# A change to a kernel

A Trainium2 kernel in raw Bass. Each change is traced through the code before it is run; then its result is given, and at the end why.

## The inputs

From the reference program:

~~~python
D_MODEL = 1024
BATCH = 1
SEQ = 256
DEPTH = 2
DEC_BATCH = 8
DEC_SEQ = 1
PAST_LEN = 2048
PAGE_SIZE = 128
N_MIXERS = 2
N_A = (DEPTH + 1) // 2
N_B = DEPTH // 2
GDN_HEADS = 8
GDN_DK = 128
GDN_DV = 128
CONV_W = 4
GDN_CHUNK = 64
GDN_CONV_DIM = GDN_HEADS * (2 * GDN_DK + GDN_DV)
GDN_PROJ = GDN_CONV_DIM + GDN_HEADS * GDN_DV + 2 * GDN_HEADS
ATT_HEADS = 8
KV_HEADS = 4
GROUP = ATT_HEADS // KV_HEADS
HEAD_DIM = D_MODEL // ATT_HEADS
ROT_DIM = HEAD_DIM // 4
ROPE_THETA = 500000.0
MOBA_BLOCK = 256
MOBA_TOPK = 3
Q_CHUNK = 16
ATT_PROJ = (ATT_HEADS + 2 * KV_HEADS) * HEAD_DIM
D_FF = 3584
N_EXPERTS = 8
TOP_K = 2
EPS = 1e-6
kernel_name = "hybrid_gdn_moba_decode_step"
~~~

The reference program's inputs, by name, type and shape:

~~~text
x_prompt: float32 [1, 256, 1024]
x_sample: float32 [8, 1, 1024]
state_conv: float32 [1, 8, 3, 3072]
state_delta: float32 [1, 8, 8, 128, 128]
cache_k: float32 [1, 160, 128, 4, 128]
cache_v: float32 [1, 160, 128, 4, 128]
page_table: int32 [8, 16]
norm_mix: float32 [2, 1024]
norm_ffn: float32 [2, 1024]
norm_final: float32 [1024]
gdn_w_in: float32 [1, 1024, 4112]
gdn_conv_w: float32 [1, 4, 3072]
gdn_a_log: float32 [1, 8]
gdn_dt_bias: float32 [1, 8]
gdn_o_norm: float32 [1, 128]
gdn_w_out: float32 [1, 1024, 1024]
att_w_in: float32 [1, 1024, 2048]
att_w_out: float32 [1, 1024, 1024]
ffn_w_gate: float32 [1, 1024, 3584]
ffn_w_up: float32 [1, 1024, 3584]
ffn_w_down: float32 [1, 3584, 1024]
moe_router: float32 [1, 1024, 8]
moe_w_gate: float32 [1, 8, 1024, 3584]
moe_w_up: float32 [1, 8, 1024, 3584]
moe_w_down: float32 [1, 8, 3584, 1024]
~~~

## The kernel

This version passes the check below. Parts that the changes do not touch are left out, as marked.

~~~python
from contextlib import ExitStack
import numpy as np
import concourse.bass as bass
from concourse import mybir
F32 = mybir.dt.float32
F32R = mybir.dt.float32r
I32 = mybir.dt.int32
ALU = mybir.AluOpType
ACT = mybir.ActivationFunctionType
AX = mybir.AxisListType.X
P = 128
D = 1024
KT = D // P
NPR = 256
NS = 8
T = NPR + NS
# ... lines 17 to 27 left out
FT = 3584 // P
# ... lines 29 to 35 left out
POS0 = N_PAGES * PAGE
SCALE = DK ** -0.5
EPS = 1e-6
BIG = 1e30
SLOTS = 8
SLOT = 4096
# ... lines 42 to 50 stand in the diff
CHUNKS = C_AOUT + 2
CAP = 128
ROUNDS = -(-T // CAP)
N = 512
PIECE = 2048
GROUPS = FT * P // N
UP_PIECES = 4 * GROUPS
# ... lines 58 to 67 stand in the diff
CST = {}
_at = 0
for _name, _n in (("ident", P), ("ones", P), ("upper", P), ("causal", P), ("before", 64), ("eps", 2), ("slot_no", CAP)):
    CST[_name] = (_at, _n)
    _at += _n
CST_N = _at
PRM = {}
_at = 0
for _name, _n in (("gain", 5 * KT), ("o_gain", 1), ("conv_w", QKV * CONV_W), ("a_log", H), ("dt_bias", H),
                  ("router", KT * NE), ("w_small", KT * 2 * H)):
    PRM[_name] = (_at, _n)
    _at += _n
# ... lines 80 to 86 stand in the diff
            return ctx.enter_context(nc.sbuf_tensor(name, shape, dt))
# ... lines 88 to 94 stand in the diff
        raw = sb("raw", [P, 2, CONV_W - 1 + T])
        conv_last = sb("conv_last", [P, QKV, CONV_W - 1])
        conv_new = sb("conv_new", [P, QKV, NS])
# ... lines 98 to 108 stand in the diff
        xe_lo = sb("xe_lo", [P, KT, CAP], F32R)
        moe_scr = sb("moe_scr", [P, 7176])
        bank = [ctx.enter_context(nc.psum_tensor(f"bank{i}", [P, 512], F32))[:, :] for i in range(8)]
        def c_(name):
            a, n = CST[name]
            return cst[:, a:a + n]
# ... lines 115 to 118 left out
        before = c_("before").rearrange("p (i j) -> p i j", i=8)
# ... lines 120 to 125 left out
        def carve(base, at, *dims):
            n = int(np.prod(dims))
            v = base[:, at:at + n]
            if len(dims) == 2:
                v = v.rearrange("p (a b) -> p a b", b=dims[1])
            if len(dims) == 3:
                v = v.rearrange("p (a b c) -> p a b c", b=dims[1], c=dims[2])
            return v
        qkv = carve(scr, 0, QKV, T)
        zT = carve(scr, QKV * T, H, T)
        nrm = carve(scr, (QKV + H) * T, 2 * H, T)
        oT = carve(scr, (QKV + H) * T, H, T)
        osq = carve(scr, (QKV + 2 * H) * T, H, T)
        core = ring[:, 4:8, :].rearrange("p s n -> p (s n)")
        ktok = carve(core, 0, NI, P)
        vtok = carve(core, 2048, NI, P)
        coefT = carve(core, 4096, NI, P)
        attT = carve(core, 6144, NI, P)
        X = carve(core, 8192, NI, P)
        Z = carve(core, 10240, NI, P)
        Y = carve(core, 12288, NI, P)
        lmask = carve(core, 14336, LEVELS, P)
        decT = carve(core, 15232, 2, GRP * P)
# ... lines 149 to 153 left out
        kv_rows = carve(core, 14336, 2, P)[0:64]
        states = ring[:, 0:2, :].rearrange("p s n -> p (s n)").rearrange("p (i v) -> p i v", v=DK)
        sm_at = [0]
        def sm(*dims):
            v = carve(small, sm_at[0], *dims)
# ... lines 159 to 168 left out
        to_end = sm(CH, H)
        e_end = sm(CH, H)
        ge_s = sm(H)
        diag8 = sm(2, 64)
        row_b = sm(2, 64)
        sk = sm(64)
# ... lines 175 to 182 stand in the diff
        cosT, sinT = rope[0:ROT, ROT:ROT + T], rope[0:ROT, ROT + T:ROT + 2 * T]
        at = 16 * T + ROPE_N
        rot_t = carve(scr, at, T); at += T
        v_tok = carve(scr, at, CH * KVH, P); at += CH * KVH * P
        prob = scr[0:64, at:at + N_PAGES * PAGE]; at += N_PAGES * PAGE
        o_att = carve(scr, at, H, T); at += H * T
        pr_s = carve(scr, at, 2, 384); at += 768
        pr_T = carve(scr, at, 2, 384); at += 768
        a_small = scr[:, at:48 * T]
        pmax, psums, prec = a_small[:, 16:20], a_small[:, 20:24], a_small[:, 24:28]
        hflat = hT[:, :, :].rearrange("p k t -> p (k t)")
# ... lines 194 to 198 left out
        def stat(rows, *dims):
            v = carve(a_small, st[0], *dims)[0:rows]
# ... lines 201 to 208 left out
        assert st[0] <= 48 * T - at
        o8 = carve(scr, at - 1536, NS, DK)[0:8]
        o_wide = carve(scr, at - 512, KVH, DK)[0:8]
# ... lines 212 to 217 left out
        over = sm(1)
        at = 0
        htok = carve(moe_scr, at, 3, D); at += 3 * D
        pick = carve(moe_scr, at, 3, CAP); at += 3 * CAP
        pick_g = carve(moe_scr, at, 3, CAP); at += 3 * CAP
        spread = moe_scr[0:CAP, at:at + T]; at += T
        s_sil = carve(moe_scr, at, 2, N); at += 2 * N
        s_act = carve(moe_scr, at, 2, N); at += 2 * N
        ye = moe_scr[0:CAP, at:at + D]; at += D
        rcmp = carve(scr, 0, 3 * NE, NE)
        req = carve(scr, 192, 3 * NE, NE)
        rmax = carve(scr, 408, 3)
        ring_full = [sem(f"ring_full{s}") for s in range(SLOTS)]
        x_loaded, prm_loaded, lmask_loaded, rope_loaded = sem("x_loaded"), sem("prm_loaded"), sem("lmask_loaded"), sem("rope_loaded")
        table_loaded = sem("table_loaded")
        stored = sem("stored")
        states_stored = sem("states_stored")
        consts_set = sem("consts_set")
        squares, sum_sq, root, normed = sem("squares"), sem("sum_sq"), sem("root"), sem("normed")
        dve_link, act_link, pool_link = sem("dve_link"), sem("act_link"), sem("pool_link")
        proj, raw_ready, conv_done, z_ready = sem("proj"), sem("raw_ready"), sem("conv_done"), sem("z_ready")
        raw_saved, conv_s_done, silu_done, small_ready = sem("raw_saved"), sem("conv_s_done"), sem("silu_done"), sem("small_ready")
        qk_sq, qk_sum, qk_root, qk_normed = sem("qk_sq"), sem("qk_sum"), sem("qk_root"), sem("qk_normed")
        gates_a, gates_e, gates_done = sem("gates_a"), sem("gates_e"), sem("gates_done")
        cum_ps, cum_sb, cum_exp = sem("cum_ps"), sem("cum_sb"), sem("cum_exp")
        rowdec, arg_done, dec_exp, ecum_row, kk_ready, coef_done = (
            sem("rowdec"), sem("arg_done"), sem("dec_exp"), sem("ecum_row"), sem("kk_ready"), sem("coef_done"))
        turned, turned_sb = sem("turned"), sem("turned_sb")
        y_ps, y_sb, x_ps, z_ps, x_sb, z_sb = sem("y_ps"), sem("y_sb"), sem("x_ps"), sem("z_ps"), sem("x_sb"), sem("z_sb")
        kdec_done, q_dec_done = sem("kdec_done"), sem("q_dec_done")
        ks_ps, w_sb, u_ps, u_sb, s_ps, s_sb, o_ps, o_sb = (
            sem("ks_ps"), sem("w_sb"), sem("u_ps"), sem("u_sb"), sem("s_ps"), sem("s_sb"), sem("o_ps"), sem("o_sb"))
        core_done = sem("core_done")
        sdiag, srow_ps, sread_ps, sdecayed, su_done, st_ps, st_sb, sou, sout_ps, snew = (
            sem("sdiag"), sem("srow_ps"), sem("sread_ps"), sem("sdecayed"), sem("su_done"), sem("st_ps"), sem("st_sb"),
# ... lines 253 to 259 stand in the diff
            sem(n) for n in ("m_silu", "m_act", "act_turned", "aT_hi_set", "aT_lo_set", "xe_hi_set", "xe_lo_set"))
        pos_ps, over_set, h_turned, h_tok = sem("pos_ps"), sem("over_set"), sem("h_turned"), sem("h_tok")
        picked, gathered, ye_sb, spread_ps, spread_sb, comb, comb_added = (
            sem("picked"), sem("gathered"), sem("ye_sb"), sem("spread_ps"), sem("spread_sb"), sem("comb"), sem("comb_added"))
        aproj, aproj_sb, rot_ps, roped, v_ps, v_sb = sem("aproj"), sem("aproj_sb"), sem("rot_ps"), sem("roped"), sem("v_ps"), sem("v_sb")
        sc_ps, sc_max, sc_exp, p_sb, pT_ps, pT_sb, po_ps, po_sb = (
            sem("sc_ps"), sem("sc_max"), sem("sc_exp"), sem("p_sb"), sem("pT_ps"), sem("pT_sb"), sem("po_ps"), sem("po_sb"))
        q_wide_set, k_read, prod_done, lnew_ps, bias_done, pexp, diag_done, probT_ps, probT_sb, v_read, o8_done, o8_turned, od_done = (
            sem(n) for n in ("q_wide_set", "k_read", "prod_done", "lnew_ps", "bias_done", "pexp", "diag_done", "probT_ps",
                             "probT_sb", "v_read", "o8_done", "o8_turned", "od_done"))
        aout, aout_added = sem("aout"), sem("aout_added")
        r_ps, r_arg, r_exp, r_gate = sem("r_ps"), sem("r_arg"), sem("r_exp"), sem("r_gate")
        mm = nc.tensor.matmul
        def tile4(n):
            return ring[:, n % SLOTS, :].rearrange("p (c k m) -> p c k m", c=4, k=KT)
        def slot_free(eng, n):
            m = n - SLOTS
            if m < 0:
                return
            if m < C_STATE:
# ... lines 280 to 291 stand in the diff
                eng.wait_ge(k_read, m - C_K + 1)
            elif m < C_AOUT:
                eng.wait_ge(v_read, m - C_V + 1)
            else:
                eng.wait_ge(aout, 4 * (m - C_AOUT + 1))
        def load_pages(eng, n, pages):
            first, cache = (C_K, k_pages) if n < C_V else (C_V, v_pages)
            slot_free(eng, n)
            for page in pages:
                entry = (n - first) * PPC + page
                at_page = eng.value_load(table[0:1, entry:entry + 1], min_val=0, max_val=cache.shape[0] - 1)
                dst = ring[:, n % SLOTS, page * (SLOT // PPC):(page + 1) * (SLOT // PPC)]
                eng.dma_start(dst, cache[bass.ds(at_page, 1)].rearrange("a p n -> p (a n)"))\
                   .then_inc(ring_full[n % SLOTS], 16)
        C_BOTH = C_K + SLOTS
        block = ctx.enter_context(nc.Block())
        @block.sync
# ... lines 309 to 316 stand in the diff
            for n in range(2):
                load(C_STATE + n, state_in[n])
            for n in range(2):
# ... lines 320 to 329 stand in the diff
            for n in range(C_K, C_AOUT):
                load_pages(sp, n, range(0, PPC) if n < C_BOTH else range(0, PPC // 2))
            for n in range(2):
                load(C_AOUT + n, att_out_w[n])
            def load_expert(e, rnd, first=False):
                v = e + NE * rnd
                for p in range(PIECES):
                    if not first or p >= RAW:
                        sp.wait_ge(split_lo, v * PIECES + (p - RAW + 1))
                    else:
                        slot = p * PIECE // SLOT
                        last = max(n for n in range(CHUNKS) if n % SLOTS == slot)
                        sp.wait_ge(v_read, last - C_V + 1)
                    row = moe_w[e * PIECES + p] if first else \
                        moe_w[bass.ds(e * PIECES + p, 1)].rearrange("a p n -> p (a n)")
                    sp.dma_start(raw_w[:, p % RAW, :], row).then_inc(piece_full[p % RAW], 16)
            load_expert(0, 0, first=True)
            with sp.Fori(1, NE) as e:
                load_expert(e, 0)
            sp.wait_ge(over_set, 1)
            over_cap = sp.value_load(more[0:1, 0:1], min_val=0, max_val=1)
            with sp.If(over_cap == 1):
                for rnd in range(1, ROUNDS):
                    with sp.Fori(0, NE) as e:
                        load_expert(e, rnd)
            sp.wait_ge(stored, 16 * STORES)
        @block.tensor
        def _(pe):
            def arrived(n):
                pe.wait_ge(ring_full[n % SLOTS], full_value(n))
            def norm_sums(i):
                pe.wait_ge(squares, i + 1)
                for k in range(KT):
                    last = mm(bank[7][:, 0:T], ones, hT[:, k, :], start=(k == 0), stop=(k == KT - 1))
# ... lines 364 to 366 left out
            for c in range(QKV + H):
                if c % 4 == 0:
                    arrived(C_IN + c // 4)
# ... lines 370 to 374 left out
                for k in range(KT):
                    if c == 0:
                        pe.wait_ge(normed, k + 1)
                    last = mm(bank[c % 4][:, 0:T], tile4(C_IN + c // 4)[:, c % 4, k, :], hT[:, k, :],
                              start=(k == 0), stop=(k == KT - 1))
                last.then_inc(proj, 1)
            for i, (t0, n) in enumerate(TOK_TILES):
                for k in range(KT):
                    last = mm(bank[4][0:n, 16 * i:16 * i + 16], hT[:, k, t0:t0 + n], w_small[:, k, :],
# ... lines 384 to 408 left out
            for g in range(NG):
                if g == 0:
                    pe.wait_ge(qk_root, 2 * H)
                elif g < 3:
# ... lines 413 to 430 left out
            arrived(C_STATE)
            arrived(C_STATE + 1)
# ... lines 433 to 537 left out
            def out_projection(first, src, src_ready, done, added):
                for d in range(KT):
                    if d % 4 == 0:
                        arrived(first + d // 4)
                    if d >= 4:
                        pe.wait_ge(added, d - 3)
                    for h in range(H):
                        if d == 0:
                            src_ready(h)
                        last = mm(bank[4 + d % 4][:, 0:T], tile4(first + d // 4)[:, d % 4, h, :], src[:, h, :],
                                  start=(h == 0), stop=(h == H - 1))
                    last.then_inc(done, 1)
            def o_ready(h):
                pe.wait_ge(o_normed, h + 1)
                if h == 0:
# ... lines 553 to 583 stand in the diff
                pe.wait_ge(aproj_sb, c + 1)
                if c >= 2:
                    pe.wait_ge(roped, c - 1)
                mm(bank[4 + c % 2][0:ROT, 0:T], rot_p, aq[:, c, :], start=True, stop=True).then_inc(rot_ps, 1)
            for c in range(16):
                if c % 4 == 0:
                    arrived(C_AIN + c // 4)
                if c >= 4:
                    pe.wait_ge(aproj_sb, c - 3)
                for k in range(KT):
                    if c == 0:
                        pe.wait_ge(normed, 2 * KT + k + 1)
                    last = mm(bank[c % 4][:, 0:T], tile4(C_AIN + c // 4)[:, c % 4, k, :], hT[:, k, :],
# ... lines 597 to 642 left out
            for c in range(2 * NS):
                n, b = C_K + c, c // 2
                arrived(n)
                keys = ring[:, n % SLOTS, :].rearrange("p (q g h t) -> p q g h t", q=2, g=4, h=KVH)
# ... lines 647 to 663 left out
            for c in range(2 * NS):
                n, b = C_V + c, c // 2
                arrived(n)
# ... lines 667 to 670 left out
                for g in range(PPC):
                    page = (c % 2) * PPC + g
                    last = mm(bank[b % 4][0:8, :], prob_T[:, page, H * b:H * (b + 1)],
                              ring[:, n % SLOTS, 512 * g:512 * (g + 1)], start=(page == 0), stop=(page == N_PAGES - 1))
# ... lines 675 to 684 left out
            pe.wait_ge(normed, 4 * KT)
            for i, (t0, n) in enumerate(TOK_TILES):
                for k in range(KT):
                    last = mm(bank[0][0:n, NE * i:NE * i + NE], hT[:, k, t0:t0 + n], router[:, k, :],
# ... lines 689 to 699 left out
            for i, (t0, n) in enumerate(TOK_TILES):
                for half in range(2):
# ... lines 702 to 704 left out
                    for j in range(4):
                        last = nc.tensor.transpose(bank[2 + half][0:n, P * j:P * (j + 1)],
                                                   hT[:, 4 * half + j, t0:t0 + n], ident)
# ... lines 708 to 724 left out
            def split_mm(out, hi, lo, w_at, first, last):
                (buf, col) = w_at
                move_hi, move_lo = w_hi[:, buf, col:col + N], w_lo[:, buf, col:col + N]
                mm(out, hi, move_hi, start=first, stop=False)
                mm(out, hi, move_lo, start=False, stop=False)
                return mm(out, lo, move_hi, start=False, stop=last)
            def expert(v, first=False):
                for p in range(PIECES):
                    pe.wait_ge(split_lo, v * PIECES + (p + 1))
                    buf = p % SPLIT
                    if p < UP_PIECES:
                        j, up, half = p // 4, (p // 2) % 2, p % 2
                        out = bank[2 * up + j % 2]
                        if p == 0:
                            pe.wait_ge(xe_lo_set, v + 1)
                        if half == 0 and (not first or j >= 2):
                            pe.wait_ge(m_act if up else m_silu, v * GROUPS + (j - 1 if j >= 2 else 0))
# ... lines 742 to 744 left out
                    else:
                        if p == UP_PIECES:
                            pe.wait_ge(spread_sb, v + 1)
                        for i in range(F_PIECE):
# ... lines 749 to 751 left out
                            for half in range(2):
                                last = split_mm(bank[4 + half], aT_hi[:, f, :], aT_lo[:, f, :],
                                                (buf, D * i + N * half), f == 0, f == FT - 1)
                    last.then_inc(piece_used, 1)
                    if not first and 5 <= p < 5 + 2 * KT and p % 2 == 1:
# ... lines 757 to 766 left out
                    if p == 24:
                        if not first:
# ... lines 769 to 776 left out
            expert(0, first=True)
# ... lines 778 to 791 left out
        def _(act):
# ... lines 793 to 797 left out
            A = nc.scalar.activation
# ... lines 799 to 804 left out
            def norm_root(i):
                act.wait_ge(sum_sq, i + 1)
                A(rms, bank[7][:, 0:T], ACT.Sqrt, bias=eps, scale=1.0 / D).then_inc(root, 1)
            act.wait_ge(consts_set, 1)
            norm_root(0)
            act.wait_ge(normed, KT)
            for c in range(QKV + 1):
                if c < QKV:
# ... lines 813 to 816 left out
                    A(raw[:, c % 2, CONV_W - 1:], bank[c % 4][:, 0:T], ACT.Copy).then_inc(raw_ready, 1)
                if c >= 1:
                    act.wait_ge(conv_done, c)
                    A(qkv[:, c - 1, 0:NPR], qkv[:, c - 1, 0:NPR], ACT.Silu).then_inc(silu_done, 1)
            act.wait_ge(conv_s_done, 1)
            A(qkv[:, :, NPR:T], qkv[:, :, NPR:T], ACT.Silu).then_inc(silu_done, 1)
            for h in range(H):
                act.wait_ge(proj, QKV + h + 1)
                A(zT[:, h, :], bank[h % 4][:, 0:T], ACT.Silu).then_inc(z_ready, 1)
            for c in range(2 * H):
                act.wait_ge(qk_sum, c + 1)
                if c < H:
                    A(nrm[:, c, :], bank[c % 4][:, 0:T], ACT.Sqrt, bias=eps_q, scale=float(DK)).then_inc(qk_root, 1)
                else:
                    A(nrm[:, c, :], bank[c % 4][:, 0:T], ACT.Sqrt, bias=eps, scale=1.0).then_inc(qk_root, 1)
            act.wait_ge(gates_a, 1)
            A(beta, ba[:, :, 0:H], ACT.Exp, scale=-1.0)
            A(e_alog, p_("a_log"), ACT.Exp)
            link(A(t_exp, t_abs, ACT.Exp, scale=-1.0))
            A(t_exp, t_exp, ACT.Ln, bias=ones[:, 0:1]).then_inc(gates_e, 1)
            act.wait_ge(cum_sb, 1)
            A(neg_ecum, cum, ACT.Exp)
            A(e_end, e_end, ACT.Exp)
            A(ge_s[0:NS], gdec[0:NS, 2, :], ACT.Exp)
            A(to_end, to_end, ACT.Exp).then_inc(cum_exp, 1)
            def untuck(g):
                for src, dst in ((0, ktok), (1, vtok)):
                    n = 2 * g + src
                    act.wait_ge(turned, n + 1)
                    A(dst[:, GRP * g:GRP * (g + 1), :].rearrange("p i n -> p (i n)"), bank[6 + n % 2][:, :],
                      ACT.Copy).then_inc(turned_sb, 1)
            for g in range(NG):
                act.wait_ge(arg_done, g + 1)
                if g >= CH:
                    A(Y[:, GRP * (g - 2):GRP * (g - 1), :].rearrange("p i n -> p (i n)"), bank[0][:, :],
                      ACT.Exp).then_inc(ecum_row, 1)
                A(decT[:, g % 2, :], decT[:, g % 2, :], ACT.Exp).then_inc(dec_exp, 1)
                untuck(g)
            for c in range(CH):
                for g in range(2):
                    act.wait_ge(o_ps, 2 * c + g + 1)
                    if c == 0 and g == 0:
                        act.wait_ge(qk_normed, 4)
                    A(oT[:, GRP * g:GRP * (g + 1), P * c:P * (c + 1)],
                      bank[6 + g][:, :].rearrange("p (h t) -> p h t", t=P), ACT.Copy).then_inc(o_sb, 1)
            for h in range(H):
# ... lines 863 to 875 stand in the diff
                if c == 0:
                    act.dma_start(rope, rope_in).then_inc(rope_loaded, 16)
                A(aq[:, c, :], bank[c % 4][:, 0:T], ACT.Copy).then_inc(aproj_sb, 1)
            for t in range(CH):
                act.wait_ge(v_ps, t + 1)
                A(v_tok[:, KVH * t:KVH * (t + 1), :].rearrange("p i n -> p (i n)"), bank[6 + t][:, :],
                  ACT.Copy).then_inc(v_sb, 1)
            def p_exp(h):
                act.wait_ge(sc_max, h + 1)
                i, m = h % 2, 2 * (h % 2)
                A(pr_s[:, i, 0:P], pr_s[:, i, 0:P], ACT.Exp, bias=pmax[:, m:m + 1], accum_out=psums[:, m:m + 1])
                A(pr_s[:, i, P:3 * P], pr_s[:, i, P:3 * P], ACT.Exp, bias=pmax[:, m + 1:m + 2],
                  accum_out=psums[:, m + 1:m + 2]).then_inc(sc_exp, 1)
            def p_turned(h):
# ... lines 890 to 892 left out
                A(pr_T[:, h % 2, :], bank[2 + h % 2][:, 0:3 * P], ACT.Copy).then_inc(pT_sb, 1)
            def p_out(h):
                act.wait_ge(po_ps, h + 1)
                A(o_att[:, h, 0:NPR], bank[4 + h % 2][:, 0:NPR], ACT.Copy).then_inc(po_sb, 1)
# ... lines 897 to 903 left out
            for n in range(C_BOTH, C_V + SLOTS):
                load_pages(act, n, range(PPC // 2, PPC))
            act.wait_ge(bias_done, 1)
            for n in range(BLOCKS):
                A(prob[:, 256 * n:256 * (n + 1)], bank[n // 2][0:64, 256 * (n % 2):256 * (n % 2 + 1)], ACT.Exp,
                  bias=biases[:, n:n + 1], scale=SCALE, accum_out=sums[:, n:n + 1])
            A(p_new, l_new, ACT.Exp, bias=m_neg, scale=SCALE).then_inc(pexp, 1)
            for i in range(2):
                act.wait_ge(probT_ps, i + 1)
                A(prob_T[:, 8 * i:8 * (i + 1), :].rearrange("p g r -> p (g r)"), bank[4 + i][:, :], ACT.Copy)\
                    .then_inc(probT_sb, 1)
            for n in range(C_V + SLOTS, C_AOUT):
# ... lines 916 to 918 left out
            A(rgate[:, :, 0:NE], rgate[:, :, 0:NE], ACT.Exp).then_inc(r_exp, 1)
            act.wait_ge(stored, 16 * 5)
            for i, (t0, n) in enumerate(TOK_TILES):
                for half in range(2):
                    m = 2 * i + half
                    act.wait_ge(h_turned, m + 1)
                    A(htok[0:n, i, 512 * half:512 * (half + 1)], bank[2 + half][0:n, :], ACT.Copy).then_inc(h_tok, 1)
            def take_gathered(v):
                for half in range(2):
                    act.wait_ge(gathered, v * 2 + (half + 1))
                    A(xe_hi[:, 4 * half:4 * half + 4, :].rearrange("p k n -> p (k n)"), bank[6 + half][:, :], ACT.Copy)\
                        .then_inc(xe_hi_set, 1)
            def take_y(v):
                act.wait_ge(piece_used, v * PIECES + PIECES)
                for half in range(2):
# ... lines 934 to 940 stand in the diff
                    if p == 2 and not first:
                        take_y(v - 1)
                    if p % 4 == 0 and 1 <= p // 4 <= GROUPS:
                        j = p // 4 - 1
                        act.wait_ge(piece_used, v * PIECES + (4 * j + 2))
                        if not first or j >= 2:
                            act.wait_ge(m_act, v * GROUPS + (j - 1 if j >= 2 else 0))
                        A(s_sil[:, j % 2, :], bank[j % 2][:, :], ACT.Silu).then_inc(m_silu, 1)
                    if p % 4 == 0 and 3 <= p // 4 < 3 + GROUPS:
                        j = p // 4 - 3
                        act.wait_ge(act_turned, v * GROUPS + (j + 1))
                        A(aT_hi[:, 4 * j:4 * j + 4, :].rearrange("p f n -> p (f n)"), bank[6 + j % 2][:, :], ACT.Copy)\
                            .then_inc(aT_hi_set, 1)
                    if p == UP_PIECES:
                        act.wait_ge(spread_ps, v + 1)
                        A(spread, bank[4][0:CAP, 0:T], ACT.Copy).then_inc(spread_sb, 1)
                    if p == PIECES - 1:
                        take_gathered(v + 1)
            take_gathered(0)
            expert(0, first=True)
# ... lines 961 to 972 left out
        def _(pool):
# ... lines 974 to 1017 left out
            pool.dma_start(deltas_out, states[:, :, :]).then_inc(states_stored, 16)
# ... lines 1019 to 1022 left out
            pool.wait_ge(states_stored, 16)
            G.memset(small[:, 766:767], 0.0).then_inc(core_done, 1)
# ... lines 1025 to 1027 left out
            pool.wait_ge(normed, 5 * KT)
            pool.dma_start(y_out, hT[:, :, :]).then_inc(stored, 16)
        @block.vector
        def _(dve):
# ... lines 1032 to 1037 left out
            def norm(i):
                V.tensor_tensor(hT[:, :, :], xT[:, :, :], xT[:, :, :], ALU.mult).then_inc(squares, 1)
                dve.wait_ge(root, i + 1)
                link(V.reciprocal(rms, rms))
                for k in range(KT):
                    V.scalar_tensor_tensor(out=hT[:, k, :], in0=xT[:, k, :], scalar=gain[:, i, k:k + 1], in1=rms,
                                           op0=ALU.mult, op1=ALU.mult).then_inc(normed, 1)
# ... lines 1045 to 1083 left out
            V.tensor_tensor(to_end, e_end, cum, ALU.subtract).then_inc(cum_sb, 1)
# ... lines 1085 to 1093 left out
            for g in range(NG):
# ... lines 1095 to 1097 left out
                for j in range(GRP):
                    c, h = (GRP * g + j) // H, (GRP * g + j) % H
                    ins = V.tensor_scalar(decT[:, g % 2, P * j:P * (j + 1)], bank[0][:, P * j:P * (j + 1)],
                                          cum[:, c, h:h + 1], 0.0, ALU.subtract, ALU.min)
# ... lines 1102 to 1124 left out
            link(V.tensor_tensor(hb(u_s), qkv[:, 2 * H:3 * H, NPR:T], hb(sk), ALU.subtract))
# ... lines 1126 to 1129 left out
            for l in range(LEVELS):
# ... lines 1131 to 1142 left out
                for g in range(NG):
                    gi = slice(GRP * g, GRP * (g + 1))
                    fl = lambda v: v[:, gi, :].rearrange("p i n -> p (i n)")
                    if l == 0:
                        idw = ident.unsqueeze(1).to_broadcast([P, GRP, P])
                        dve.wait_ge(y_sb, g + 1)
                        V.tensor_tensor(X[:, gi, :], idw, Y[:, gi, :], ALU.subtract).then_inc(x_sb, 1)
                        dve.wait_ge(z_ps, g + 1)
                        V.tensor_tensor(Z[:, gi, :], idw, bank[6 + g % 2][:, :].rearrange("p (i n) -> p i n", i=GRP),
                                        ALU.subtract).then_inc(z_sb, 1)
                    else:
                        if l < LEVELS - 1:
                            dve.wait_ge(x_ps, NG * (l - 1) + g + 1)
                            V.tensor_tensor(fl(X), fl(X), bank[4 + g % 2][:, :], ALU.subtract).then_inc(x_sb, 1)
                        dve.wait_ge(z_ps, NG * l + g + 1)
                        V.tensor_tensor(fl(Z), fl(Z), bank[6 + g % 2][:, :], ALU.subtract).then_inc(z_sb, 1)
# ... lines 1159 to 1206 left out
                                            op0=ALU.mult, op1=ALU.mult))
                V.tensor_tensor(oT[:, h, :], oT[:, h, :], zT[:, h, :], ALU.mult).then_inc(o_normed, 1)
            def add_out(done, added):
                for d in range(KT):
                    dve.wait_ge(done, d + 1)
                    V.tensor_tensor(xT[:, d, :], xT[:, d, :], bank[4 + d % 4][:, 0:T], ALU.add).then_inc(added, 1)
# ... lines 1213 to 1228 stand in the diff
            for c in range(12):
                a = aq[0:ROT, c, :]
                dve.wait_ge(rot_ps, c + 1)
                if c >= 1:
                    dve.wait_ge(roped, c)
                V.tensor_tensor(rot_t[0:ROT, :], bank[4 + c % 2][0:ROT, 0:T], sinT, ALU.mult)
# ... lines 1235 to 1326 left out
            V.tensor_tensor(rgate[:, :, 0:NE], rl, rmax.unsqueeze(2).to_broadcast([P, 3, NE]), ALU.subtract).then_inc(r_arg, 1)
# ... lines 1328 to 1348 left out
            def pick_tokens(v):
                at_v = slice(v, v + 1) if isinstance(v, int) else bass.ds(v, 1)
# ... lines 1351 to 1355 left out
            def rest_of_gathered(v):
                for half in range(2):
                    dve.wait_ge(xe_hi_set, v * 2 + (half + 1))
                    part = slice(4 * half, 4 * half + 4)
                    last = V.tensor_tensor(xe_lo[:, part, :].rearrange("p k n -> p (k n)"), bank[6 + half][:, :],
                                           xe_hi[:, part, :].rearrange("p k n -> p (k n)").bitcast(F32), ALU.subtract)
# ... lines 1362 to 1365 left out
            def expert(v, first=False):
                for p in range(PIECES):
                    dve.wait_ge(split_hi, v * PIECES + (p + 1))
                    V.tensor_tensor(w_lo[:, p % SPLIT, :], raw_w[:, p % RAW, :], w_hi[:, p % SPLIT, :].bitcast(F32),
                                    ALU.subtract).then_inc(split_lo, 1)
                    if not first and 9 <= p < 9 + 2 * KT and p % 2 == 1:
                        add_combined(v - 1, (p - 9) // 2)
                    if p >= 6 and (p - 6) % 4 == 0 and (p - 6) // 4 < GROUPS:
                        j = (p - 6) // 4
                        dve.wait_ge(m_silu, v * GROUPS + (j + 1))
                        dve.wait_ge(piece_used, v * PIECES + (4 * j + 4))
                        if not first or j >= 2:
# ... lines 1378 to 1380 left out
                    if p % 4 == 0 and 3 <= p // 4 < 3 + GROUPS:
# ... lines 1382 to 1384 left out
                        V.tensor_tensor(aT_lo[:, part, :].rearrange("p f n -> p (f n)"), bank[6 + j % 2][:, :],
                                        aT_hi[:, part, :].rearrange("p f n -> p (f n)").bitcast(F32), ALU.subtract)\
# ... lines 1387 to 1391 left out
                    if p == PIECES - 1:
# ... lines 1393 to 1395 left out
            expert(0, first=True)
# ... lines 1397 to 1411 left out
def _constants():
    r = np.arange(P)
    c = {
        "ident": np.eye(P), "ones": np.ones((P, P)), "upper": r[:, None] <= r[None, :],
        "causal": np.where(r[None, :] <= r[:, None], 0.0, -BIG),
        "before": np.tile((np.arange(8)[None, :] < np.arange(8)[:, None]).reshape(1, 64), (P, 1)),
        "eps": np.tile(np.array([[EPS, EPS * DK]]), (P, 1)), "slot_no": np.tile(np.arange(CAP)[None], (P, 1)),
    }
    cst = np.concatenate([np.asarray(c[n], np.float32) for n in CST], axis=1)
# ... lines 1421 to 1423 left out
        same = (r[:, None] // (2 * s)) == (r[None, :] // (2 * s))
        masks.append(same & ((r[:, None] // s) % 2 == 1) & ((r[None, :] // s) % 2 == 0))
    lmask = np.stack(masks, axis=1).reshape(P, LEVELS * P).astype(np.float32)
# ... lines 1427 to 1431 left out
    pos = np.concatenate([np.arange(NPR), np.full(NS, POS0)]).astype(np.float32)
# ... lines 1433 to 1438 left out
def kernel(**inputs):
    import numpy as _np
    import concourse.bacc as _bacc
    from concourse import mybir as _mybir
    from concourse.bass_utils import run_bass_kernel_spmd as _run
    a = {k: _np.asarray(v) for k, v in inputs.items()}
    cont = _np.ascontiguousarray
    def columns(w, per_chunk):
        k, n = w.shape
# ... lines 1448 to 1459 stand in the diff
        return _np.concatenate([wide.reshape(NE, UP_PIECES, P, PIECE), tall.reshape(NE, -1, P, PIECE)], axis=1)\
            .reshape(NE * PIECES, P, PIECE)
    x = _np.concatenate([a["x_prompt"][0], a["x_sample"][:, 0]], axis=0)
    cst, lmask, rope = _constants()
    gains = _np.stack([a["norm_mix"][0], a["norm_ffn"][0], a["norm_mix"][1], a["norm_ffn"][1], a["norm_final"]])
    w_in = a["gdn_w_in"][0]
    n_wide = (QKV + H) * P
    prm = {
        "gain": gains.reshape(5, KT, P).transpose(2, 0, 1), "o_gain": a["gdn_o_norm"][0][:, None],
        "conv_w": a["gdn_conv_w"][0].reshape(CONV_W, QKV, P).transpose(2, 1, 0),
        "a_log": _np.tile(a["gdn_a_log"][0][None], (P, 1)), "dt_bias": _np.tile(a["gdn_dt_bias"][0][None], (P, 1)),
        "router": a["moe_router"][0].reshape(KT, P, NE).transpose(1, 0, 2),
        "w_small": w_in[:, n_wide:].reshape(KT, P, 2 * H).transpose(1, 0, 2),
    }
    given = {
        "x": x.reshape(T, KT, P).transpose(2, 1, 0),
        "cst": cst, "lmask": lmask, "rope": rope,
        "prm": _np.concatenate([prm[n].reshape(P, -1) for n in PRM], axis=1),
        "conv": a["state_conv"][0].reshape(NS, CONV_W - 1, QKV, P).transpose(3, 2, 1, 0),
        "table": a["page_table"].reshape(1, -1),
# ... lines 1480 to 1486 stand in the diff
        "att_out": columns(a["att_w_out"][0], 4),
        "moe": experts(a["moe_w_gate"][0], a["moe_w_up"][0], a["moe_w_down"][0]),
    }
    outs = {"y": (P, KT, T), "convp": (P, QKV, CONV_W - 1), "convs": (P, QKV, CONV_W - 1, NS),
            "deltap": (P, H, DK), "deltas": (P, H * NS, DK), "kv": (P, 2 * KVH, T)}
    nc = _bacc.Bacc("TRN2", target_bir_lowering=False, num_devices=1)
    arrays, args = {}, []
    for name, v in given.items():
        arrays[f"in_{name}"] = cont(v)
        args.append(nc.dram_tensor(f"in_{name}", v.shape, _mybir.dt.from_np(v.dtype), kind="ExternalInput").ap())
    for name, shape in outs.items():
        args.append(nc.dram_tensor(f"out_{name}", shape, F32, kind="ExternalOutput").ap())
    program(nc, *args)
    r = _run(nc, [arrays], core_ids=[0]).results[0]
    y = r["out_y"].transpose(2, 1, 0).reshape(T, D)
    kv = r["out_kv"].transpose(2, 1, 0)
    convs = r["out_convs"].transpose(3, 2, 1, 0).reshape(1, NS, CONV_W - 1, QKV * P)
    deltas = r["out_deltas"].reshape(DK, H, NS, DK).transpose(2, 1, 0, 3)[None]
    return (y[None, :NPR], y[NPR:, None],
            r["out_convp"].transpose(2, 1, 0).reshape(1, 1, CONV_W - 1, QKV * P),
# ... lines 1507 to 1509 left out
~~~

## The check

Each version is built for the chip and then run in the instruction-level simulator with its race detector on. The run must end, and the outputs must be finite and agree with the reference within bounds. A version can fail by a data race, a semaphore race, a deadlock, NaN or inf, wrong values, a read of memory that it has not written, or a refusal by the build. The simulator fills memory that was never written with NaN and refuses most reads of bytes that still belong to an earlier tile. The race detector takes semaphore waits and drains, with what follows from them, as order. Queue order serves between TensorE's matmuls and transposes, except in the row-tile case below; on another engine it does not order a compute instruction's write after an earlier compute instruction's read, whatever the distance. It also counts as data races, when nothing orders them, two engines on one PSUM bank and 32-partition quadrant, reads included; two matmuls from different row tiles of one tiling mode into one bank and quadrant; and two Pool instructions in which different Q7 cores both read or both write the same 16 partitions, the cores being counted from each operand's start partition. A wait on an engine's compute instruction covers its earlier compute instructions. Most reads of SBUF or PSUM bytes last written under another tensor's name are refused, padding included.

## Change 1, to the kernel above

~~~diff
--- before.py
+++ after.py
@@ -42,9 +42,7 @@
 C_IN = 0
 C_STATE = C_IN + 8
 C_OUT = C_STATE + 2
-C_GU = C_OUT + 2
-C_DOWN = C_GU + FT // 2
-C_AIN = C_DOWN + KT
+C_AIN = C_OUT + 2 + 4
 C_K = C_AIN + 4
 C_V = C_K + 2 * NS
 C_AOUT = C_V + 2 * NS
@@ -58,10 +56,15 @@
 F_PIECE = PIECE // D
 PIECES = UP_PIECES + FT // F_PIECE
 RAW = 7
+F_RAW = 6
+F_TILES = PIECE // P
+F_ACTS = 4
 SPLIT = 3
-assert PIECES % RAW == 0 and PIECES % SPLIT == 0
+assert PIECES % RAW == 0 and PIECES % SPLIT == 0 and C_AIN % SLOTS == 0
 STORES = 6
 def fills_per_chunk(n):
+    if C_OUT + 2 <= n < C_AIN:
+        return 0
     return 16 * (PPC if C_K <= n < C_AOUT else 1)
 def full_value(n):
     return sum(fills_per_chunk(m) for m in range(n % SLOTS, n + 1, SLOTS))
@@ -80,7 +83,7 @@
 PRM_N = _at
 ROPE_N = ROT + 2 * T
 def program(nc, x_in, cst_in, lmask_in, rope_in, prm_in, conv_in, table_in, gdn_in_w, state_in, gdn_out_w,
-            ffn_gu, ffn_down, att_in_w, k_pages, v_pages, att_out_w, moe_w,
+            ffn_w, att_in_w, k_pages, v_pages, att_out_w, moe_w,
             y_out, convp_out, convs_out, deltap_out, deltas_out, kv_out):
     with ExitStack() as ctx:
         def sb(name, shape, dt=F32):
@@ -88,7 +91,6 @@
         def sem(name):
             return ctx.enter_context(nc.semaphore(name))
         xT = sb("xT", [P, KT, T])
-        hT = sb("hT", [P, KT, T])
         cst = sb("cst", [P, CST_N])
         prm = sb("prm", [P, PRM_N])
         conv_prev = sb("conv_prev", [P, QKV, CONV_W - 1, NS])
@@ -98,11 +100,17 @@
         small = sb("small", [P, 768])
         table = sb("table", [1, NS * N_PAGES], I32)
         more = sb("more", [1, 1], I32)
-        with nc.sbuf_tensor("ring", [P, SLOTS, SLOT], F32) as ring, nc.sbuf_tensor("scr", [P, 48 * T], F32) as scr:
+        with nc.sbuf_tensor("hT", [P, KT, T], F32) as hT, nc.sbuf_tensor("ring", [P, SLOTS, SLOT], F32) as ring, \
+                nc.sbuf_tensor("scr", [P, 48 * T], F32) as scr:
             pass
+        fh_lo = sb("fh_lo", [P, KT, T], F32R)
         raw_w = sb("raw_w", [P, RAW, PIECE])
         w_hi = sb("w_hi", [P, SPLIT, PIECE], F32R)
         w_lo = sb("w_lo", [P, SPLIT, PIECE], F32R)
+        with nc.sbuf_tensor("f_hi", [P, FT, T], F32R) as f_hi, nc.sbuf_tensor("f_lo", [P, FT, T], F32R) as f_lo, \
+                nc.sbuf_tensor("fh_hi", [P, KT, T], F32R) as fh_hi:
+            pass
+        f_tmp = raw_w[:, F_RAW, 0:F_ACTS * T].rearrange("p (i t) -> p i t", t=T)
         aT_hi = sb("aT_hi", [P, FT, CAP], F32R)
         aT_lo = sb("aT_lo", [P, FT, CAP], F32R)
         xe_hi = sb("xe_hi", [P, KT, CAP], F32R)
@@ -175,8 +183,6 @@
         sq_ = sm(64)
         qk_ = sm(64)
         u_s = sm(64)
-        sil = carve(scr, 47 * T - T, 2, T)
-        aT = carve(scr, 0, FT, T)
         aq = carve(scr, 0, 16, T)
         rope = scr[:, 16 * T:16 * T + ROPE_N]
         rot_p = rope[:, 0:ROT]
@@ -253,7 +259,9 @@
             sem("sou"), sem("sout_ps"), sem("snew"))
         osq_done, osum, oroot, o_normed = sem("osq_done"), sem("osum"), sem("oroot"), sem("o_normed")
         outp, out_added = sem("outp"), sem("out_added")
-        f_gate, f_up, f_silu, f_act, f_down, f_added = (sem(f"f_{n}") for n in ("gate", "up", "silu", "act", "down", "added"))
+        f_split_hi, f_split_lo, f_used, f_silu, f_act, f_hi_set, f_lo_set, fh_hi_set, fh_lo_set, f_added = (
+            sem(n) for n in ("f_split_hi", "f_split_lo", "f_used", "f_silu", "f_act", "f_hi_set", "f_lo_set", "fh_hi_set",
+                             "fh_lo_set", "f_added"))
         piece_full = [sem(f"piece_full{i}") for i in range(RAW)]
         split_hi, split_lo, piece_used = sem("split_hi"), sem("split_lo"), sem("piece_used")
         m_silu, m_act, act_turned, aT_hi_set, aT_lo_set, xe_hi_set, xe_lo_set = (
@@ -280,12 +288,11 @@
                 eng.wait_ge(proj, 4 * (m + 1))
             elif m < C_OUT:
                 eng.wait_ge(states_stored, 16)
-            elif m < C_GU:
-                eng.wait_ge(outp, 4 * (m - C_OUT + 1))
-            elif m < C_DOWN:
-                eng.wait_ge(f_up, 2 * (m - C_GU + 1))
             elif m < C_AIN:
-                eng.wait_ge(f_down, m - C_DOWN + 1)
+                slot = n % SLOTS
+                eng.wait_ge(f_split_lo, PIECES - F_RAW + 2 * (slot + 1) if 2 * slot + 2 <= F_RAW else PIECES)
+                if 2 * slot + 2 > F_RAW:
+                    eng.wait_ge(f_used, PIECES)
             elif m < C_K:
                 eng.wait_ge(aproj, 4 * (m - C_AIN + 1))
             elif m < C_V:
@@ -309,8 +316,6 @@
         def _(sp):
             def load(n, src, size=SLOT):
                 slot_free(sp, n)
-                if 4 <= n - C_STATE < 8:
-                    sp.wait_ge(core_done, 1)
                 sp.dma_start(ring[:, n % SLOTS, 0:size], src).then_inc(ring_full[n % SLOTS], 16)
             for n in range(8):
                 load(C_IN + n, gdn_in_w[n])
@@ -320,10 +325,14 @@
                 load(C_OUT + n, gdn_out_w[n])
             sp.wait_ge(proj, 4 * 8)
             sp.dma_start(core[:, 14336:15232], lmask_in).then_inc(lmask_loaded, 16)
-            for n in range(FT // 2):
-                load(C_GU + n, ffn_gu[n])
-            for n in range(KT):
-                load(C_DOWN + n, ffn_down[n], FT * P)
+            for p in range(PIECES):
+                if p >= F_RAW:
+                    sp.wait_ge(f_split_lo, p - F_RAW + 1)
+                elif p < 4:
+                    sp.wait_ge(states_stored, 16)
+                else:
+                    sp.wait_ge(outp, 4)
+                sp.dma_start(raw_w[:, p % F_RAW, :], ffn_w[p]).then_inc(piece_full[p % F_RAW], 16)
             for n in range(4):
                 load(C_AIN + n, att_in_w[n])
             sp.wait_ge(table_loaded, 16)
@@ -553,31 +562,38 @@
                     pe.wait_ge(o_sb, 4)
                     pe.wait_ge(s_sb, 4)
             out_projection(C_OUT, oT, o_ready, outp, out_added)
-            def feed_forward(e, slot_of, wait_full, gate_s, up_s, act_s, down_s, added_s):
-                for f in range(FT):
-                    if f % 2 == 0:
-                        wait_full(f // 2)
-                    w = ring[:, slot_of(f // 2), :].rearrange("p (f u k m) -> p f u k m", f=2, u=2, k=KT)
-                    pe.wait_ge(act_s, e * FT + f - 1) if not isinstance(e, int) or e * FT + f >= 2 else None
-                    for u, s in ((0, gate_s), (1, up_s)):
-                        for k in range(KT):
-                            last = mm(bank[2 * (f % 2) + u][:, 0:T], w[:, f % 2, u, k, :], hT[:, k, :],
-                                      start=(k == 0), stop=(k == KT - 1))
-                        last.then_inc(s, 1)
-                for d in range(KT):
-                    wait_full(FT // 2 + d)
-                    w = ring[:, slot_of(FT // 2 + d), 0:FT * P].rearrange("p (f m) -> p f m", m=P)
-                    if not isinstance(e, int) or e * KT + d >= 3:
-                        pe.wait_ge(added_s, e * KT + d - 2)
-                    for f in range(FT):
-                        if d == 0:
-                            pe.wait_ge(act_s, e * FT + f + 1)
-                        last = mm(bank[4 + d % 3][:, 0:T], w[:, f, :], aT[:, f, :], start=(f == 0), stop=(f == FT - 1))
-                    last.then_inc(down_s, 1)
             norm_sums(1)
-            pe.wait_ge(normed, 2 * KT)
-            feed_forward(0, lambda i: (C_GU + i) % SLOTS, lambda i: arrived(C_GU + i),
-                         f_gate, f_up, f_act, f_down, f_added)
+            def weight_tiles(p):
+                pe.wait_ge(f_split_lo, p + 1)
+                return [w[:, p % SPLIT, :].rearrange("p (i m) -> p i m", m=P) for w in (w_hi, w_lo)]
+            def stationary_mm(out, hi, lo, move_hi, move_lo, first, last):
+                mm(out, hi, move_hi, start=first, stop=False)
+                mm(out, hi, move_lo, start=False, stop=False)
+                return mm(out, lo, move_hi, start=False, stop=last)
+            for f in range(FT):
+                hi, lo = weight_tiles(f)
+                if f >= 2:
+                    pe.wait_ge(f_act, f - 1)
+                for up in range(2):
+                    for k in range(KT):
+                        if f == 0 and up == 0:
+                            pe.wait_ge(fh_lo_set, k + 1)
+                        i = KT * up + k
+                        last = stationary_mm(bank[2 * (f % 2) + up][:, 0:T], hi[:, i, :], lo[:, i, :],
+                                             fh_hi[:, k, :], fh_lo[:, k, :], k == 0, k == KT - 1)
+                last.then_inc(f_used, 1)
+            for n in range(KT * FT):
+                d, f, i = n // FT, n % FT, n % F_TILES
+                if i == 0:
+                    hi, lo = weight_tiles(FT + n // F_TILES)
+                if d == 0:
+                    pe.wait_ge(f_lo_set, f + 1)
+                if f == 0 and d >= 3:
+                    pe.wait_ge(f_added, d - 2)
+                last = stationary_mm(bank[4 + d % 3][:, 0:T], hi[:, i, :], lo[:, i, :], f_hi[:, f, :], f_lo[:, f, :],
+                                     f == 0, f == FT - 1)
+                if i == F_TILES - 1:
+                    last.then_inc(f_used, 1)
             norm_sums(2)
             def rotate(c):
                 pe.wait_ge(rope_loaded, 16)
@@ -863,13 +879,35 @@
                 act.wait_ge(osum, h + 1)
                 A(osq[:, h, :], bank[2 + h % 2][:, 0:T], ACT.Sqrt, bias=eps, scale=1.0 / DK).then_inc(oroot, 1)
             norm_root(1)
-            def silus(e, gate_s, act_s, silu_s):
-                for f in range(FT):
-                    act.wait_ge(gate_s, e * FT + f + 1)
-                    if not isinstance(e, int) or e * FT + f >= 2:
-                        act.wait_ge(act_s, e * FT + f - 1)
-                    A(sil[:, f % 2, :], bank[2 * (f % 2)][:, 0:T], ACT.Silu).then_inc(silu_s, 1)
-            silus(0, f_gate, f_act, f_silu)
+            def split_f(p):
+                act.wait_ge(piece_full[p % F_RAW], 16 * (p // F_RAW + 1))
+                if p >= SPLIT:
+                    act.wait_ge(f_used, p - SPLIT + 1)
+                A(w_hi[:, p % SPLIT, :], raw_w[:, p % F_RAW, :], ACT.Copy).then_inc(f_split_hi, 1)
+            def silu_f(f):
+                act.wait_ge(f_used, f + 1)
+                if f >= F_ACTS:
+                    act.wait_ge(f_lo_set, f - F_ACTS + 1)
+                A(f_tmp[:, f % F_ACTS, :], bank[2 * (f % 2)][:, 0:T], ACT.Silu).then_inc(f_silu, 1)
+            def hi_f(f):
+                act.wait_ge(f_act, f + 1)
+                A(f_hi[:, f, :], f_tmp[:, f % F_ACTS, :], ACT.Copy).then_inc(f_hi_set, 1)
+            act.wait_ge(outp, KT)
+            act.wait_ge(core_done, 1)
+            for p in range(SPLIT):
+                split_f(p)
+            for k in range(KT):
+                act.wait_ge(normed, KT + k + 1)
+                A(fh_hi[:, k, :], hT[:, k, :], ACT.Copy).then_inc(fh_hi_set, 1)
+            for p in range(SPLIT, PIECES):
+                if p < FT:
+                    split_f(p)
+                if 0 <= p - 4 < FT:
+                    hi_f(p - 4)
+                if 0 <= p - 3 < FT:
+                    silu_f(p - 3)
+                if p >= FT:
+                    split_f(p)
             norm_root(2)
             for c in range(16):
                 act.wait_ge(aproj, c + 1)
@@ -934,7 +972,8 @@
                     A(ye[:, N * half:N * (half + 1)], bank[4 + half][:, :], ACT.Copy).then_inc(ye_sb, 1)
             def expert(v, first=False):
                 for p in range(PIECES):
-                    act.wait_ge(piece_full[p % RAW], v * (16 * PIECES // RAW) + 16 * (p // RAW + 1))
+                    dense_fills = PIECES // F_RAW if p % RAW < F_RAW else 0
+                    act.wait_ge(piece_full[p % RAW], v * (16 * PIECES // RAW) + 16 * (dense_fills + p // RAW + 1))
                     if not first or p >= SPLIT:
                         act.wait_ge(piece_used, v * PIECES + (p - SPLIT + 1))
                     A(w_hi[:, p % SPLIT, :], raw_w[:, p % RAW, :], ACT.Copy).then_inc(split_hi, 1)
@@ -1213,16 +1252,43 @@
                 dve.wait_ge(added, KT)
             add_out(outp, out_added)
             norm(1)
-            def gated(e, up_s, silu_s, act_s):
-                for f in range(FT):
-                    dve.wait_ge(silu_s, e * FT + f + 1)
-                    dve.wait_ge(up_s, e * FT + f + 1)
-                    V.tensor_tensor(aT[:, f, :], sil[:, f % 2, :], bank[2 * (f % 2) + 1][:, 0:T], ALU.mult)\
-                        .then_inc(act_s, 1)
-            gated(0, f_up, f_silu, f_act)
-            for d in range(KT):
-                dve.wait_ge(f_down, d + 1)
+            def rest_of_piece(p):
+                dve.wait_ge(f_split_hi, p + 1)
+                V.tensor_tensor(w_lo[:, p % SPLIT, :], raw_w[:, p % F_RAW, :], w_hi[:, p % SPLIT, :].bitcast(F32),
+                                ALU.subtract).then_inc(f_split_lo, 1)
+            def gated(f):
+                dve.wait_ge(f_silu, f + 1)
+                dve.wait_ge(f_used, f + 1)
+                a = f_tmp[:, f % F_ACTS, :]
+                V.tensor_tensor(a, a, bank[2 * (f % 2) + 1][:, 0:T], ALU.mult).then_inc(f_act, 1)
+            def rest_of_act(f):
+                dve.wait_ge(f_hi_set, f + 1)
+                V.tensor_tensor(f_lo[:, f, :], f_tmp[:, f % F_ACTS, :], f_hi[:, f, :].bitcast(F32), ALU.subtract)\
+                    .then_inc(f_lo_set, 1)
+            def add_f(d):
+                dve.wait_ge(f_used, FT + (FT * (d + 1) - 1) // F_TILES + 1)
                 V.tensor_tensor(xT[:, d, :], xT[:, d, :], bank[4 + d % 3][:, 0:T], ALU.add).then_inc(f_added, 1)
+            for p in range(SPLIT):
+                rest_of_piece(p)
+            for k in range(KT):
+                dve.wait_ge(fh_hi_set, k + 1)
+                V.tensor_tensor(fh_lo[:, k, :], hT[:, k, :], fh_hi[:, k, :].bitcast(F32), ALU.subtract)\
+                    .then_inc(fh_lo_set, 1)
+            added = 0
+            for p in range(SPLIT, PIECES):
+                if p < FT:
+                    rest_of_piece(p)
+                if 0 <= p - 4 < FT:
+                    rest_of_act(p - 4)
+                if 0 <= p - 3 < FT:
+                    gated(p - 3)
+                if p >= FT:
+                    rest_of_piece(p)
+                while added < KT and FT + (FT * (added + 1) - 1) // F_TILES <= p - SPLIT:
+                    add_f(added)
+                    added += 1
+            for d in range(added, KT):
+                add_f(d)
             dve.wait_ge(f_added, KT)
             norm(2)
             dve.wait_ge(rope_loaded, 16)
@@ -1448,12 +1514,11 @@
         t = w.reshape(k // P, P, n // (P * per_chunk), per_chunk, P).transpose(2, 1, 3, 0, 4)
         return cont(t.reshape(t.shape[0], P, -1))
     def gate_up(g, u):
-        e = g.shape[0]
-        parts = [w.reshape(e, KT, P, FT // 2, 2, P).transpose(0, 3, 2, 4, 1, 5) for w in (g, u)]
-        return cont(_np.stack(parts, axis=4)).reshape(e * (FT // 2), P, SLOT)
+        parts = [w.reshape(KT, P, FT, P).transpose(2, 1, 0, 3) for w in (g, u)]
+        return _np.stack(parts, axis=2).reshape(FT, P, PIECE)
     def down(w):
-        e = w.shape[0]
-        return cont(w.reshape(e, FT, P, KT, P).transpose(0, 3, 2, 1, 4)).reshape(e * KT, P, FT * P)
+        tiles = w.reshape(FT, P, KT, P).transpose(2, 0, 1, 3).reshape(-1, F_TILES, P, P)
+        return tiles.transpose(0, 2, 1, 3).reshape(-1, P, PIECE)
     def experts(g, u, w):
         wide = _np.stack([m.reshape(NE, 2, KT // 2, P, GROUPS, N).transpose(0, 4, 1, 3, 2, 5) for m in (g, u)], axis=2)
         tall = w.reshape(NE, FT // F_PIECE, F_PIECE, P, D).transpose(0, 1, 3, 2, 4)
@@ -1480,7 +1545,7 @@
         "gdn_in": columns(w_in[:, :n_wide], 4),
         "state": a["state_delta"][0].transpose(2, 1, 0, 3).reshape(DK, 2, SLOT).transpose(1, 0, 2),
         "gdn_out": columns(a["gdn_w_out"][0], 4),
-        "ffn_gu": gate_up(a["ffn_w_gate"], a["ffn_w_up"]), "ffn_down": down(a["ffn_w_down"]),
+        "ffn_w": _np.concatenate([gate_up(a["ffn_w_gate"], a["ffn_w_up"]), down(a["ffn_w_down"])]),
         "att_in": columns(a["att_w_in"][0], 4),
         "k_pages": a["cache_k"][0].transpose(0, 3, 2, 1).reshape(-1, P, KVH * PAGE),
         "v_pages": a["cache_v"][0].reshape(-1, PAGE, KVH * DK),
~~~

### Trace

1. Inventory, in diff order.
- Chunk numbers: C_GU and C_DOWN go; `C_AIN = C_OUT + 2 + 4`.
- New F_RAW, F_TILES, F_ACTS; `fills_per_chunk` gives 0 for the dummy chunks.
- Signature: `ffn_w` replaces two inputs.
- `hT` moves into the released group with `ring` and `scr`; `fh_lo`, `f_hi`, `f_lo`, `fh_hi` are new, `f_tmp` is a view of `raw_w[:, 6]`.
- `sil` and `aT` go. New f_ semaphores.
- `slot_free`: a new branch for m below C_AIN.
- SP: the core_done wait leaves `load`; a piece loop over `raw_w` replaces the chunk loads.
- PE, ACT, DVE: the dense FFN becomes hi/lo split products on banks 0-3 and 4-6.
- MoE `expert`: adds `dense_fills`. Host: new packing.

2. Constants. GROUPS = 28*128/512 = 7, UP_PIECES = 28, F_PIECE = 2, PIECES = 28 + 14 = 42. C_STATE = 8, C_OUT = 10, C_AIN = 16, C_K = 20, C_V = 36, C_AOUT = 52, CHUNKS = 54. 42 divides by 7, 3 and 6, and 16 % 8 = 0, so the assert holds.

3. Addresses, per partition, relative to the start of `ring`. `hT` is 8*264*4 = 8448 bytes just below it, and `fh_lo`, the same size, lands exactly on it. `raw_w` is 0-57344, w_hi 57344-81920, w_lo 81920-106496, f_hi 106496-136064, f_lo to 165632, fh_hi to 174080. `ring` ends at 131072, `scr` at 181760. Nothing passes the old end. A ring slot is 16384 bytes, so raw buffers 2s and 2s+1 fill slot s: slot 0 is raw 0 and 1, slot 1 is raw 2 and 3, slot 2 is raw 4 and 5, and f_tmp (raw 6) is the first half of slot 3.

4. Is `fh_lo` over `hT` safe? `V.tensor_tensor(fh_lo[:, k, :], hT[:, k, :], fh_hi...)` is an exact in-place subtract. ACT's read of hT[k] comes first, by `fh_hi_set`. PE's last read of hT (norm_sums(1)) precedes root. `norm(2)` rewrites all of hT after `dve.wait_ge(f_added, KT)`, which follows the last PE read of fh_lo. Closed, for names too: hT is written before being read again.

5. First pieces. p = 0..3 (slots 0, 1) wait `states_stored`; p = 4, 5 (slot 2) wait `outp` 4, when chunk C_OUT = 10, slot 2, has been used. f_tmp, w_hi, w_lo and f_hi touch slots 3-7 and `scr`; ACT first waits `outp` KT and `core_done`, and DVE follows through f_split_hi. fh_hi overlies oT, whose last PE reads precede outp 8. What core_done covers lies partly in omitted lines. Nothing printed opposes it.

6. Piece loop. SP issues p only after f_split_lo >= p-5. p = 6: f_split_lo 1, raw 0 consumed. p = 20: 15. p = 41: f_split_lo >= 36, so pieces 0..35 are consumed, while pieces 36..41 (raw 0..5) may be in flight or unread. Each piece_full has one DMA outstanding at a time, so its multiples of 16 are sound within this loop.

7. Could the engines lock? ACT p = 3: split_f(3) waits f_used 1, after three prior splits; PE f = 0 supplies it. p = 28: hi_f(24), silu_f(25), then split_f(28) with f_used 26. PE's piece 29 needs f_lo_set 28, that is rest_of_act(27) at p = 31, which needs hi_f(27), issued before split_f(31). split_f(31) waits f_used 29, piece 28, which needs only f_lo_set 16. DVE p = 32 calls add_f(0), f_used 30; pieces 28 and 29 are split by then. No cycle appears.

8. PSUM: up/gate for f uses banks 2*(f%2)+{0,1}; PE waits f_act f-1 before reuse, and f_act follows both the silu read and the gated read. Down uses 4 + d%3, with f_added d-2. Bank 7 is left to the norms. No conflict.

9. The handover from pieces to attention chunks. After p = 41, SP runs `load(C_AIN + n, att_in_w[n])`, n = 0..3, chunks 16..19, slots 0..3. `load` is now only `slot_free(sp, n)` and the DMA. In `slot_free`, m = n - SLOTS:
- n = 16: m = 8. `m < C_STATE` is 8 < 8, false; `elif m < C_OUT` is 8 < 10, true, so the wait is `states_stored` 16, met long before.
- n = 17: m = 9, the same branch.
- n = 18: m = 10, the new branch, slot 2: f_split_lo >= 36 + 6 = 42.
- n = 19: m = 11, slot 3: f_split_lo 42 and f_used 42.

So is anything else holding chunks 16 and 17? The new expression `PIECES - F_RAW + 2 * (slot + 1)` would give 38 for slot 0 and 40 for slot 1, but those slots never reach it, being caught by the `m < C_OUT` branch. SP's own history gives f_split_lo >= 36 only.

10. Consequence. Chunk 16 writes `ring[:, 0, :]`, bytes 0-16384, which is raw_w 0 and 1, holding pieces 36 and 37. Their readers are ACT's `A(w_hi[...], raw_w[:, p % F_RAW, :], ACT.Copy)` and DVE's `rest_of_piece`, neither of which is waited for. Piece 36's consumption would be f_split_lo 37. Chunk 17 does the same to pieces 38 and 39. The DMA writes of pieces 36-39 on the same queue are not waited for either: the Trainium skill's DMA page says that two DMAs through one engine are not ordered and that only the completion semaphore orders them. Hence unordered write-write and read-write pairs on SBUF, on every schedule as far as declared order goes. The Activation engine cannot even have finished splitting piece 36 by a declared edge.

11. Remaining places. MoE: piece_full 0..5 carry 7 dense fills, piece_full[6] none; `dense_fills` matches. load_expert's `last` for slots 0..3 is chunks 48..51, all V chunks. C_AOUT now sits in slots 4 and 5, under w_hi and w_lo; ACT's expert follows the router, and so aout. Rope's DMA follows aproj 1, after the FFN. Operands: F32R tiles are written by ACT and DVE and read by PE, as w_hi and w_lo already were.

12. Weighing. Deadlock, bank conflict and allocation found no support. The handover in steps 9-10 is a missing order that does not depend on timing: the load of att_in_w into slots 0 and 1 collides with pieces 36-39. Corrupted weights, or a refusal to read bytes now under `ring`, would be the symptom if timing is bad, but the race detector should meet the unordered access first. The forecast is a data race on SBUF.

Verdict before the run: it fails with a data race (chance of passing: 4 in 100).

### Result

The version failed with a data race.

~~~text
RaceCondition: Single-core race (core 0)
WRITE(ring) without proper synchronization with prior op WRITE(raw_w) that updates piece_full0 to 112, but this WRITE only waited on piece_full0 >= 96. Both are SDMA packets (numbered per (queue, engine) ring, over the whole run, in the order their producers registered them): prior is packets on HWDGE queue of SP (qSPDynamicHW) engines 0,1,2,3,4,5,6,7,8,9,10,11,12,13,14,15 (#49 on engine 0); current is packets on HWDGE queue of SP (qSPDynamicHW) engines 0,1,2,3,4,5,6,7,8,9,10,11,12,13,14,15 (#55 on engine 0): same ring (engine 0), but no packet from #49 up to (not including) #55 carries DMB or [cut]
Prior Instruction I-143 :  SP DMACopy wait:S[f_split_lo]>=31 out=[dt.float32@raw_w_set:[[14336, 128], [1, 2048]]] in=[dt.float32@in_ffn_w_set+9437184:[[2048, 128], [1, 2048]]] queue=qSPDynamicHW mode=Copy oob_is_err=True cce_op=AluOpType.bypass single_packet=False ant_dge_precooked=True  update:S[piece_full0]+=16
Current Instruction I-155 :  SP DMACopy wait:S[states_stored]>=16 out=[dt.float32@ring_set:[[32768, 128], [1, 4096]]] in=[dt.float32@in_att_in_set:[[4096, 128], [1, 4096]]] queue=qSPDynamicHW mode=Copy oob_is_err=True cce_op=AluOpType.bypass single_packet=False ant_dge_precooked=True  update:S[ring_full0]+=16
~~~

## Trying a fix

Steps 9 and 10 found this fault. Prior I-143 is piece 36, raising piece_full0 to 112 after f_split_lo >= 31; current I-155 is chunk 16, waiting only for states_stored >= 16. The message is cut after "DMB or". Chunks 16 and 17 must reach the new slot branch, which gives f_split_lo 38 and 40.

~~~diff
--- before.py
+++ after.py
@@ -287,6 +287,4 @@
             if m < C_STATE:
                 eng.wait_ge(proj, 4 * (m + 1))
-            elif m < C_OUT:
-                eng.wait_ge(states_stored, 16)
             elif m < C_AIN:
                 slot = n % SLOTS
~~~

Chunks 16 and 17 now wait for the last readers of raw buffers 0 to 3, which also follow those pieces' full piece_full counts. SP already waits states_stored before piece 0, so dropping that branch loses no order. No count of increments or space changes, and the splits need no attention chunk, so no cycle arises. The remaining risk is a second fault in the new overlays, or in left-out readers of scr and ring. Chance of passing: 80 in 100.

The patched version passed the check.

The run confirms that the removed branch was the fault and that nothing hidden behind it fails the check; the patched version was not run on a chip. The patch cures the fault: chunks 16 and 17 now wait for f_split_lo 38 and 40, just what their slots need. It gives up only the faulty overlap with unsplit pieces 36 to 39, and the change stays otherwise whole.

## Why change 1 failed

The same queue does not order one DMA's write after another's. The rule stands on the Trainium skill's DMA page: the completion semaphore orders them, and here f_split_lo carries that order on to SP. A chip could be harmed as well, with attention weights and FFN pieces overwriting each other (not run). In the original kernel C_AIN was 34, so m was 26 to 29 and the load waited on f_down.

The trace in hindsight. The forecast was right. Steps 9 and 10 decided it, and both hold: the message shows the very pair of writes that they name for piece 36. The reads of pieces 36 to 39 and chunk 17's writes were left unordered by the same branch; the message names one pair only.

Step 3 is wrong in one detail, on which nothing turned: raw buffer 6 is the first half of slot 3, but f_tmp takes only F_ACTS * T = 1056 of its 2048 columns.

Step 5 on core_done, and step 11 on the router following aout, rested partly on left-out lines. The patched version leaves those parts untouched and passed, which settles them for the simulator. Its pass also supports the deadlock walk of step 7 and the bank count of step 8 there; neither is settled for the chip.

To carry over. When a change renumbers chunks and gives ring slots a new occupant, run the slot-free branch chain with the first reloaded chunk numbers: an earlier range test can catch them and wait on the old occupant instead of the new one.
